# A change to a kernel

A Trainium2 kernel in raw Bass. Each change is traced through the code before it is run; then its result is given, and at the end why.

## The inputs

From the reference program:

~~~python
D_MODEL = 1024
BATCH = 1
SEQ = 512
DEPTH = 1
GRID_W = 64
CTX_LEN = 256
DN_HEADS = 4
DN_DK = 128
DN_DV = 128
DN_QK = DN_HEADS * DN_DK
DN_WIDTH = DN_HEADS * DN_DV
DN_CONV_DIM = 2 * DN_QK + DN_WIDTH
SHORT_CONV = 7
CHUNK = 64
CF_CH = 512
CF_K = 31
D_MIX = DN_WIDTH + CF_CH
OFF_Z = DN_CONV_DIM
OFF_BA = OFF_Z + DN_WIDTH
OFF_CF = OFF_BA + 4 * DN_HEADS
D_IN = OFF_CF + 2 * CF_CH
N_EXPERTS = 64
TOP_K = 6
N_GROUPS = 8
TOPK_GROUPS = 4
D_EXPERT = 256
D_SHARED = 256
ROUTED_SCALE = 2.5
MOE_BLOCK = 128
EPS = 1e-6
DEPTH_2 = 2
HEAD_DIM = 64
D_MIX_2 = D_MODEL
N_GH = 4
GROUP_W = N_GH * HEAD_DIM
IDX_HEADS = 8
IDX_DIM = 64
TOPK_MAX = 256
RET_THETA = 10000.0
GLA_DK = HEAD_DIM // 2
GLA_RANK = 16
GLA_TAU = 16.0
DIFF_DK = HEAD_DIM // 2
ROPE_THETA = 500000.0
ROPE_FRAC = 4
D_FF = 4 * D_MODEL
Q_BLOCK = 128
NEG_INF = -1e30
IN_COLS = sum(IN_SPLITS)
_drawn_inputs = setup_inputs
def setup_inputs(seed=0):
    out = dict(first_inputs(seed))
    for name, value in second_inputs(seed + 1).items():
        if name != "x":
            out[name + "_2"] = value
    return out
def setup_inputs(seed=0):
    import zlib
    import numpy as np
    out = dict(_drawn_inputs(seed))
    spreads = {}
    factors = {'c_ctx': 3.892,
     'dn_norm_g': 2.672,
     'cf_ln_g': 2.974,
     'cf_ln_b': 3.465,
     'attn_pre_g_2': 2.794,
     'attn_post_g_2': 5.723,
     'mlp_pre_g_2': 5.631,
     'mlp_post_g_2': 5.83,
     'gla_ba_2': 5.307,
     'lam_q1_2': 5.341,
     'lam_k1_2': 4.022,
     'lam_q2_2': 8.0,
     'lam_k2_2': 6.051,
     'head_norm_g_2': 5.362}
    for name, (base, spread) in spreads.items():
        noise = np.random.default_rng([zlib.crc32(name.encode()), seed]).standard_normal(out[name].shape)
        drawn = base * np.exp(spread * noise) if base else spread * noise
        out[name] = jnp.asarray(drawn.astype(out[name].dtype))
    for name, factor in factors.items():
        out[name] = (out[name] * factor).astype(out[name].dtype)
    return out
~~~

## The kernel

This version passes the check below. Parts that the changes do not touch are left out, as marked.

~~~python
from contextlib import ExitStack
import math
import numpy as np
import concourse.bass as bass
from concourse import mybir
F32 = mybir.dt.float32
I32 = mybir.dt.int32
U32 = mybir.dt.uint32
ACT = mybir.ActivationFunctionType
ALU = mybir.AluOpType
AX = mybir.AxisListType
P = 128
T = 512
NT = T // P
D = 1024
KD = D // P
EPS = 1e-6
# ... lines 18 to 20 left out
    def __init__(self, nc):
        super().__init__()
        self.nc, self.sems = nc, []
# ... lines 24 to 29 left out
    def __init__(self, ctx, nc, name):
        self.sem = nc.alloc_semaphore(name)
        ctx.sems.append(self.sem)
        self.n = self.base = 0
    def up(self, by=1):
        self.n += by
        return by
# ... lines 37 to 40 left out
class Turn:
    def __init__(self, nc, ctx, name, banks, ident):
        self.nc, self.banks, self.ident = nc, banks, ident
        self.turned, self.copied = Signal(ctx, nc, name + "_turned"), Signal(ctx, nc, name + "_copied")
    def pe(self, blocks):
        n = self.turned.n
        if n >= len(self.banks):
            self.nc.tensor.wait_ge(self.copied.sem, n - len(self.banks) + 1)
        for src, bank_cols in blocks:
            mm = self.nc.tensor.transpose(self.banks[n % len(self.banks)][0:src.shape[1], bank_cols], src,
                                          self.ident[0:src.shape[0], 0:src.shape[0]])
        mm.then_inc(self.turned.sem, self.turned.up())
    def bank(self, eng):
        n = self.copied.n
        eng.wait_ge(self.turned.sem, n + 1)
        return self.banks[n % len(self.banks)]
class Modulation:
    HALF, GROUPS = 256, 4
    def __init__(self, nc, ctx, name, jobs, slots, acc, rows, bank, ones, out):
        self.nc, self.slots, self.acc, self.rows = nc, slots, acc, rows
        self.bank, self.ones, self.out = bank, ones, out
        self.halves = [(w.rearrange("(k p) n -> p k n", p=P)[:, :, c:c + self.HALF], cond)
                       for w, cond in jobs for c in range(0, w.shape[1], self.HALF)]
        self.tiles = len(self.halves) // 2
        self.loaded = [Signal(ctx, nc, f"{name}_loaded{r}") for r in range(len(slots))]
        self.step, self.scaled, self.reduced, self.copied = (
            Signal(ctx, nc, f"{name}_{s}") for s in ("step", "scaled", "reduced", "copied"))
        self.stored = [Signal(ctx, nc, f"{name}_stored{r}") for r in range(2)]
        self.given, self.product, self.copy = 0, 0, 0
# ... lines 70 to 108 left out
    def pe(self):
        n = self.product
        self.product += 1
        pe = self.nc.tensor
        pe.wait_ge(self.scaled.sem, 2 * (n + 1))
        if n >= 1:
            pe.wait_ge(self.copied.sem, n)
        width = 512 // self.GROUPS
        for g in range(self.GROUPS):
            mm = pe.matmul(self.bank[32 * g:32 * g + 1, 0:width], self.ones, self.acc[n % 2][:, g * width:(g + 1) * width], start=True, stop=True)
        mm.then_inc(self.reduced.sem, self.reduced.up())
# ... lines 120 to 131 left out
    def wait_stored(self, eng):
        for r in range(2):
            eng.wait_ge(self.stored[r].sem, 16 * (self.tiles // 2))
class RowModulation:
    COLS, GROUPS = 512, 4
    def __init__(self, nc, ctx, name, jobs, slots, rows, out):
        self.nc, self.slots, self.rows, self.out = nc, slots, rows, out
        self.parts = [(w.rearrange("(k p) n -> p k n", p=P)[:, :, c:c + self.COLS], cond)
                      for w, cond in jobs for c in range(0, w.shape[1], self.COLS)]
        self.tiles = len(self.parts)
        self.loaded = [Signal(ctx, nc, f"{name}_loaded{r}") for r in range(len(slots))]
        self.product, self.copied = Signal(ctx, nc, f"{name}_product"), Signal(ctx, nc, f"{name}_copied")
        self.stored = [Signal(ctx, nc, f"{name}_stored{r}") for r in range(2)]
# ... lines 145 to 149 left out
    def pe(self, bank, half):
        n, pe, depth, width = self.product.n, self.nc.tensor, len(self.slots), self.COLS // self.GROUPS
        w, cond = self.slots[n % depth], self.parts[n][1]
        if half == 0:
            pe.wait_ge(self.loaded[n % depth].sem, 16 * (n // depth + 1))
            if n >= 1:
                pe.wait_ge(self.copied.sem, n)
        for k in range(half * KD // 2, (half + 1) * KD // 2):
            for g in range(self.GROUPS):
                mm = pe.matmul(bank[32 * g:32 * g + 1, 0:width], cond[:, k:k + 1], w[:, k, g * width:(g + 1) * width],
                               start=k == 0, stop=k == KD - 1)
        if half == 1:
            mm.then_inc(self.product.sem, self.product.up())
# ... lines 163 to 172 left out
    def wait_stored(self, eng):
        for r in range(2):
            eng.wait_ge(self.stored[r].sem, 16 * (self.tiles // 2))
NC_ = 256
NCT = NC_ // P
TA = NC_ + T
NTA = TA // P
# ... lines 180 to 190 left out
TILE_AT = ((0, 1, 2, 3, 4, 5), (1, 0, 5, 4, 3, 2))
AK_ID, AK_TRI, AK_BLK, AK_HALF, AK_ONE, AK_EYE = (n * P for n in (0, 1, 3, 4, 6, 7))
AK_LOWER, AK_LEVEL = AK_EYE + CH_, AK_EYE + CH_ + P
AK_COLS = AK_LEVEL + INV * P
def mixer_constants():
# ... lines 196 to 210 left out
    for l in range(INV):
        blk, half = i >> (l + 1), (i >> l) & 1
        low = (blk[:, None] == blk[None]) & (half[:, None] == 1) & (half[None] == 0)
        for d in range(2):
# ... lines 215 to 221 stand in the diff
            return ctx.enter_context(nc.sbuf_tensor(f"{name}_a", [parts, cols], dt))
        def sig(name):
            return Signal(ctx, nc, f"{name}_a")
        CBW = TA + 4 * PAD
        COW = CBW - 2 * PAD
        AR = sb("arena", KD * TA + H1 * TA + 2 * CBW + 2 * COW)
        ring = sb("ring", 2 * 4096)
        K = sb("consts", AK_COLS)
        QK = sb("kT_qT", H1 * TA + H1 * T)
        TOK = sb("tok", 2 * NTA * 512)
        Z = sb("z", NT * 512)
        CFO = sb("cf_o", 8 * T + NT * 512)
        SQ = sb("squares", 2 * TA)
# ... lines 235 to 237 left out
        VR, VC = SQ, sb("vcols", 2 * P)
        MC = sb("modcols", 32)
        S = sb("small", 512)
        NG, LG, LB = sb("norm_g", P), sb("ln_g", 512), sb("ln_b", 512)
        PS = ctx.enter_context(nc.psum_tensor("ps_a", [P, 8, 512], F32))
# ... lines 243 to 245 left out
        x3 = part(X, 0, NT * D, a=NT)
        c3 = part(Z, 0, NCT * D, a=NCT)
        xn = part(TOK, 0, NTA * D, a=NTA)
        hT = part(AR, 0, KD * TA, a=KD)
# ... lines 250 to 258 left out
        ident, ones = part(K, AK_ID, P), part(K, AK_ONE, P)
# ... lines 260 to 264 left out
        ms, rs = S[:, 0:8], S[:, 8:16]
# ... lines 266 to 268 left out
        own_v, own_a, own_g = sig("dve"), sig("act"), sig("pool")
        minus_half = S[:, 472:488]
# ... lines 271 to 288 left out
        before = [max([m for m in range(n) if slot_of[m] == slot_of[n]], default=None) for n in range(len(tiles))]
# ... lines 290 to 313 left out
        ld_ident, ld_const, ld_x, ld_ctx, ld_vec, ld_gate, ld_bc = (sig(n) for n in ("ld_ident", "ld_const", "ld_x", "ld_ctx", "ld_vec", "ld_gate", "ld_bc"))
# ... lines 315 to 339 left out
        vec_turned, vec_cols, silu_e, silu = sig("vec_turned"), sig("vec_cols"), sig("silu_e"), sig("silu")
# ... lines 341 to 361 left out
        mod_mm, mod_rows, mod_turned, mod_cols = sig("mod_mm"), sig("mod_rows"), sig("mod_turned"), sig("mod_cols")
# ... lines 363 to 402 left out
        sq, c_sq, rs_s, x_norm, c_norm = sig("sq"), sig("c_sq"), sig("rs"), sig("xn"), sig("cn")
# ... lines 404 to 464 left out
        later = RowModulation(nc, ctx, "later_a", [(w_mod[:, 2 * D:6 * D], csc[:, 0:8]), (mod_w_2, csc2)],
                           [ring[:, r * 4096:(r + 1) * 4096].rearrange("p (k n) -> p k n", k=KD) for r in (1, 0)],
                           [SQ[:, 1088 + r * P:1088 + (r + 1) * P] for r in range(2)], mod_later)
# ... lines 468 to 806 left out
        def both(a):
            return a.rearrange("p (d h w) -> p d h w", d=2, h=4)
# ... lines 809 to 815 left out
        LAST = NTA - 1
# ... lines 817 to 1182 left out
        w_mm, w_fin = sig("w_mm"), sig("w_fin")
# ... lines 1184 to 1198 left out
        def heads_dve():
# ... lines 1200 to 1209 left out
            for t in range(NT):
                for half in range(2):
# ... lines 1212 to 1217 left out
                    dve_.tensor_tensor(x3[:, t, c_], x3[:, t, c_], tmp, ALU.add).then_inc(w_fin.sem, w_fin.up())
        def heads_out_act(k):
            turn = cturn_h if k >= 4 else dturn_h
            b = turn.bank(act_)
            act_.activation(heT[:, k, :], b, ACT.Copy).then_inc(turn.copied.sem, turn.copied.up())
        def heads_turn_pe(k):
            turn, src = (cturn_h, cft) if k >= 4 else (dturn_h, o3)
            turn.pe([(src[:, t, (k % 4) * P:(k % 4 + 1) * P], slice(t * P, (t + 1) * P)) for t in range(NT)])
# ... lines 1226 to 1228 left out
        def heads_pool():
            early, late = osum[:, 4:12], osum.rearrange("p (t h) -> p t h", h=4)[:, 0:NT:3, :]
            for n, r in enumerate((early, late)):
                half = minus_half[:, 0:8]
                if n == 1:
                    half = half.rearrange("p (t h) -> p t h", h=4)
                pool_.wait_ge(on_sq.sem, 2 * (n + 1))
# ... lines 1236 to 1241 stand in the diff
            w[1] = slot(taken[0])
# ... lines 1243 to 1254 left out
            for n in range(2 * NT):
                if n >= 4:
                    pe_.wait_ge(w_fin.sem, n - 3)
# ... lines 1258 to 1262 left out
        def _(sp):
            loads_sp(sp)
            for n in range(len(tiles)):
                if n == FIRST_IN + 1 + len(MOD_SHIFT):
                    rows_sp(sp)
                    sp.dma_start(K[:, AK_TRI:AK_COLS], consts[:, AK_TRI:AK_COLS]).then_inc(ld_const.sem, ld_const.up(16))
                if n == len(tiles) - 2:
                    sp.wait_ge(w_used.sem, 10)
                    later.load(sp, 0)
                    sp.wait_ge(z_mm.sem, NT)
                    for m in range(1, later.tiles):
                        later.load(sp, m)
                    sp.wait_ge(later.product.sem, later.tiles)
# ... lines 1276 to 1278 left out
            for r in range(2):
# ... lines 1280 to 1289 stand in the diff
            pe_.wait_ge(silu.sem, 1)
# ... lines 1291 to 1308 left out
        def _(act):
# ... lines 1310 to 1330 left out
            gates_out_act()
# ... lines 1332 to 1337 stand in the diff
            cond_dve()
# ... lines 1339 to 1363 left out
N_BIG, LOOPED, UNROLL, N_EARLY = 16, 2, 2, 3
# ... lines 1365 to 1367 left out
N_HUGE = 2
# ... lines 1369 to 1378 left out
BK_EARLY, BK_FIRST, BK_DEST = BK_STEPS + 4, BK_STEPS + 4 + NE, BK_STEPS + 5 + NE
# ... lines 1380 to 1382 left out
def moe_constants():
# ... lines 1384 to 1397 left out
    for t in range(NT):
# ... lines 1399 to 1405 stand in the diff
    with Scope(nc) as ctx:
        def sb(name, cols, parts=P, dt=F32):
            return ctx.enter_context(nc.sbuf_tensor(f"{name}_m", [parts, cols], dt))
        def sig(name):
# ... lines 1410 to 1421 stand in the diff
        R = [sb(f"route{i}", NT * NE) for i in range(7)]
# ... lines 1423 to 1433 left out
        PS = ctx.enter_context(nc.psum_tensor("ps_m", [P, 8, 512], F32))
# ... lines 1435 to 1445 stand in the diff
        dn_cols = [W[:, r * 6144 + 4096:(r + 1) * 6144] for r in range(3)] + [XN[:, 0:2048], XN[:, 2048:4096]]
        gu_w = [c.rearrange("p (m k n) -> p k m n", k=KD, m=2) for c in gu_cols]
# ... lines 1448 to 1522 stand in the diff
        scores, sel, keepf, mask, wd, t1, t2 = [r[:, :] for r in R]
        def v3(a, n=NE):
            return a.rearrange("p (t e) -> p t e", e=n)
        def router_pe():
            pe_.wait_ge(ld_rw.sem, 32)
            for t in range(NT):
                for k in range(KD):
                    mm = pe_.matmul(PS[:, 0, t * NE:(t + 1) * NE], hT[:, k, t * P:(t + 1) * P], rw[:, k, :], start=k == 0, stop=k == KD - 1)
            mm.then_inc(ro_mm.sem, ro_mm.up())
        def router_act():
            act_.wait_ge(ro_mm.sem, 1)
            act_.activation(scores, PS[:, 0, 0:NT * NE], ACT.Exp, scale=-1.0).then_inc(ro_e.sem, ro_e.up())
        def router_dve():
# ... lines 1536 to 1544 left out
            for n in range(NT * GROUPS):
                V.max(R4[:, n * 8:n * 8 + 8], sel[:, n * 8:n * 8 + 8]).then_inc(own_v.sem, own_v.up())
# ... lines 1547 to 1592 left out
        cnt, above_n, ties, rank, big, cap, base, tmp, extra, nob, upto, jump, before, huge, behind = [CB[0:NE, n:n + 1] for n in range(15)]
        order_p = PS[:, 6, 64:64 + NE]
        base_row, cap_row, jump_row = [RS[:, n * NE:(n + 1) * NE].rearrange("p (o e) -> p o e", o=1).to_broadcast([P, NT, NE]) for n in range(3)]
        def ranks_dve():
# ... lines 1597 to 1603 left out
            V.scalar_tensor_tensor(JK[0:NE, NE:2 * NE], PS[0:NE, 0, 0:NE], cnt, K[0:NE, BK_ELOWER:BK_ELOWER + NE], ALU.is_equal, ALU.mult,
                                   accum_out=ties).then_inc(own_v.sem, own_v.up())
# ... lines 1606 to 1702 left out
        def weights_dve():
# ... lines 1704 to 1707 left out
            V.tensor_reduce(above, v3(wd), AX.X, ALU.add).then_inc(own_v.sem, own_v.up())
# ... lines 1709 to 1715 left out
        def picked_dve(t):
            V = dve_
            for k in range(TOP6):
# ... lines 1719 to 1721 left out
                V.scalar_tensor_tensor(o, sel[:, t * NE:(t + 1) * NE], SL[:, t * 8 + k:t * 8 + k + 1], wd[:, t * NE:(t + 1) * NE],
                                       ALU.is_equal, ALU.mult, accum_out=WK[:, t * 8 + k:t * 8 + k + 1]).then_inc(own_v.sem, own_v.up())
            V.wait_ge(own_v.sem, own_v.n)
        hot_part = [XN[:, t * TOP6 * P:(t + 1) * TOP6 * P].rearrange("p (k n) -> p k n", k=TOP6) for t in range(NT)]
        hot_block = [[GT[:, (t * TOP6 + k) * NBLK:(t * TOP6 + k + 1) * NBLK] for k in range(TOP6)] for t in range(NT)]
        def counts_pe():
            pe_.wait_ge(ro_mask.sem, 1)
            early = K[:, BK_EARLY:BK_EARLY + NE]
            pe_.matmul(PS[:, 0, 0:NE], ones, early, start=True, stop=False)
            for j in range(NT):
                pe_.matmul(PS[:, 0, 0:NE], ones, mask[:, j * NE:(j + 1) * NE], start=False, stop=j == NT - 1)
            pe_.matmul(PS[0:NE, 0, NE:NE + 1], early, ones[:, 0:1], start=True, stop=False)
# ... lines 1734 to 1738 left out
                    mm = pe_.matmul(PS[:, 1, t * NE:(t + 1) * NE], strict if j == t else ones, mask[:, j * NE:(j + 1) * NE], start=j == 0, stop=j == t)
# ... lines 1740 to 1746 stand in the diff
            pe_.wait_ge(ro_rows.sem, 1)
# ... lines 1748 to 1759 left out
        def shared_pe(c, m, k0=0, k1=KD):
            pe_.wait_ge(ld_sh.sem, 16 * 2)
            for k in range(k0, k1):
                mm = pe_.matmul(PS[:, 2 + 2 * c + m, :], shw[:, k, m, c * P:(c + 1) * P], hT[:, k, :], start=k == 0, stop=k == KD - 1)
            if m == 1 and k1 == KD:
                mm.then_inc(sg_mm.sem, sg_mm.up())
        def shared_down_pe(n):
            t, half = n // 2, n % 2
            if n == 0:
                pe_.wait_ge(sg_a.sem, 2)
                pe_.wait_ge(ld_shd.sem, 32)
# ... lines 1771 to 1779 left out
        def shared_down_act(n):
            act_.wait_ge(sd_mm.sem, n + 1)
            act_.activation(SH[:, n * 512:(n + 1) * 512], PS[:, 6 + n % 2, :], ACT.Copy).then_inc(sd_ev.sem, sd_ev.up())
# ... lines 1783 to 1788 left out
        x_mm, x_ev, gu_mm, gu_silu, gu_a, at_mm, at_ev, dn_mm, dn_done, dn_ev_a, dn_ev_v = (
            sig(n) for n in ("x_mm", "x_ev", "gu_mm", "gu_silu", "gu_a", "at_mm", "at_ev", "dn_mm", "dn_done", "dn_ev_a", "dn_ev_v"))
        padded, y_all = sig("padded"), sig("y_all")
        hg = [GT[:, i * D:(i + 1) * D].rearrange("p (k s) -> p k s", k=KD) for i in range(2)]
        block_of, experts_of, resident = [], [], []
        def single_passes(r):
            both = N_EARLY <= r < N_EARLY + N_HUGE
# ... lines 1796 to 1986 left out
        def pe_blocks():
# ... lines 1988 to 2018 left out
            down_pe(N_STATIC + 1, slots_of[N_STATIC + 1], [n + static_loads[loop_slot[1]]], n * UNROLL + (N_STATIC - 1))
# ... lines 2020 to 2026 stand in the diff
        def out_act(ring, done, before):
# ... lines 2028 to 2030 left out
            act_.activation(YB[:, ring * D:ring * D + 512], PS[:, 4, :], ACT.Copy).then_inc(dn_ev_a.sem, 1)
        def act_blocks():
# ... lines 2033 to 2054 left out
            for ring in range(RING_IO):
                if ring in loop_ring:
                    act_.wait_ge(y_stored[ring].sem, n * 16 + 16 * static_rows[ring])
                    act_.wait_ge(ga_loaded[ring].sem, n * 16 + 16 * (static_rows[ring] + 1))
                else:
                    act_.wait_ge(y_stored[ring].sem, 16 * static_rows[ring])
# ... lines 2061 to 2067 stand in the diff
                dve_.wait_ge(at_mm.sem, done)
            dve_.tensor_tensor(SA[:, DE:2 * DE], SA[:, 0:DE], PS[:, 2, DE:2 * DE], ALU.mult).then_inc(gu_a.sem, 1)
# ... lines 2070 to 2074 left out
        def copy_a_dve(s, done):
            dve_.wait_ge(at_mm.sem, done + 1)
            dve_.tensor_copy(AT[:, (s % 2) * DE:(s % 2 + 1) * DE], PS[:, 3, 0:DE]).then_inc(at_ev.sem, 1)
# ... lines 2078 to 2109 left out
        def diag_dve(t):
            if t == 0:
                dve_.wait_ge(sd_mm.sem, 2 * NT)
            for k in range(N_PE):
                dve_.tensor_scalar(diag[t][k], ident, WK[:, t * 8 + k:t * 8 + k + 1], None, ALU.mult).then_inc(diags.sem, diags.up())
        def combine_sp(sp):
            for dst, src in first_vectors:
                sp.dma_start(dst, src).then_inc(vectors_loaded.sem, vectors_loaded.up(16))
            sp.wait_ge(sd_mm.sem, 2 * NT)
            sp.dma_start(GB, gate_row.to_broadcast([P, D])).then_inc(rows_back.sem, rows_back.up(16))
            sp.dma_start(GF, g_final.rearrange("(a n) -> a n", a=1).to_broadcast([P, D])).then_inc(rows_back.sem, rows_back.up(16))
            sp.wait_ge(gu_mm.sem, freed_by[X_LAST] + 1)
            sp.dma_start(x3, x_rows.rearrange("(t p) d -> p t d", p=P)).then_inc(x_back.sem, x_back.up(16))
            sp.wait_ge(dn_done.sem, XN_FREE + 1)
            sp.dma_start(tile_dst, tile_src).then_inc(tile_loaded.sem, tile_loaded.up(16))
            sp.wait_ge(y_all.sem, 1)
            rows = y_rows.rearrange("(t p k) d -> t p k d", p=P, k=8)
            for t in range(NT):
# ... lines 2128 to 2134 stand in the diff
                dve_.wait_ge(own_v.sem, own_v.n)
# ... lines 2136 to 2139 left out
            for t in range(NT):
                dve_.tensor_tensor(x3[:, t, :], x3[:, t, :], sh3[:, t, :], ALU.add).then_inc(own_v.sem, own_v.up())
        block = ctx.enter_context(nc.Block())
        @block.sync
        def _(sp):
# ... lines 2145 to 2153 stand in the diff
                n = src.shape[0]
                sp.dma_start(dst[:, 0:n], src.rearrange("(a n) -> a n", a=1).to_broadcast([P, n])).then_inc(landed.sem, landed.up(16))
# ... lines 2156 to 2162 stand in the diff
            sp.dma_start(gate_row, GB[0:1, :]).then_inc(gate_out.sem, gate_out.up(16))
# ... lines 2164 to 2167 left out
        def _(pool):
            pool.memset(minus_half, -0.5).then_inc(own_g.sem, own_g.up())
# ... lines 2170 to 2172 left out
            pool_blocks()
# ... lines 2174 to 2207 stand in the diff
            ranks_dve()
# ... lines 2209 to 2218 left out
CH = 64
# ... lines 2220 to 2241 left out
def layer_constants():
# ... lines 2243 to 2245 left out
        blk, half = i >> (l + 1), (i >> l) & 1
        c[:, K_MASK + l * P:K_MASK + (l + 1) * P] = (blk[:, None] == blk[None]) & (half[:, None] != half[None])
    q = np.arange(T)
    for h in range(L2_HEADS):
# ... lines 2250 to 2252 left out
        later = (q[None] // CH) > (i[:, None] // CH)
        val = np.where(same, g ** np.abs(dist), np.where(later, g ** np.maximum(dist, 0), 0.0))
        c[:, K_D + h * T:K_D + (h + 1) * T] = val * HD ** -0.5
    f32 = np.float32
    for o, half, theta in ((0, 32, 10000.0), (32, 8, 500000.0)):
# ... lines 2258 to 2264 left out
def vector_rows(VR, p, mod, c_2):
# ... lines 2266 to 2271 stand in the diff
        self.HT, self.PN, self.GR = sb("hT", KD * T), sb("pT_notsel", 4096), sb("gates", D)
        self.AR, self.ring = sb("arena", PW * NT + 12 * T), sb("ring", (RING - 1) * 8 * 512)
        self.GL = sb("gla", 3 * T)
        self.GF = self.GL[:, 0:D]
# ... lines 2276 to 2282 stand in the diff
    with Scope(nc) as ctx:
        signals = []
        def sb(name, cols, parts=P, dt=F32):
            return ctx.enter_context(nc.sbuf_tensor(f"{name}_l", [parts, cols], dt))
        def sig(name):
            signals.append(Signal(ctx, nc, f"{name}_l"))
            return signals[-1]
        HT, AR, ring, PN, GR, GL, GF, yk, diag = kept.HT, kept.AR, kept.ring, kept.PN, kept.GR, kept.GL, kept.GF, kept.yk, kept.diag
        SM = sb("work", 2048)
        K = sb("consts", K_COLS)
# ... lines 2293 to 2299 stand in the diff
        POS = sb("pos", NT, dt=I32)
        PS = ctx.enter_context(nc.psum_tensor("ps_l", [P, 8, 512], F32))
        x3 = X[:, :].rearrange("p (t d) -> p t d", t=NT)
        hT = HT[:, :].rearrange("p (k t) -> p k t", k=KD)
        proj = AR[:, 0:PW * NT].rearrange("p (t c) -> p t c", t=NT)
        TB = AR[:, PW * NT:PW * NT + 12 * T].rearrange("p (b t) -> p b t", b=12)
        xn = PN[:, :].rearrange("p (t d) -> p t d", t=NT)
        fT = AR[:, 0:NFF * T].rearrange("p (m t) -> p m t", m=NFF)
        spare = AR[:, NFF * T:]
# ... lines 2309 to 2313 left out
        ident = unit[:, :]
# ... lines 2315 to 2322 left out
        ms_b, ms_n, rs_b, rs_n = S[:, 0:8], S[:, 8:12], S[:, 12:16], first_rs
        mx, sumc, rec = S[:, 24:32], S[:, 32:40], S[:, 40:48]
        lam = S[:, 88:92]
        gl8 = S[:, 96:104]
        top = S[:, 104:112]
        csc, cse = S[:, 120:128], S[:, 128:136]
        posf = S[:, 136:140]
# ... lines 2330 to 2336 stand in the diff
        own_v = own_dve[0]
# ... lines 2338 to 2352 left out
        ctx.sems += [first_loaded.sem] + [y.sem for y in y_low + y_high]
# ... lines 2354 to 2373 left out
        ld_angle, ld_const, ld_pos, ld_row, ld_gate = (sig(n) for n in ("ld_angle", "ld_const", "ld_pos", "ld_row", "ld_gate"))
# ... lines 2375 to 2386 left out
        def gate_sp(sp, l, g):
            p, mod = params[l], mods[l]
# ... lines 2389 to 2399 left out
        vec_turned, vec_cols, silu_e, silu = sig("vec_turned"), sig("vec_cols"), sig("silu_e"), sig("silu")
        mod_cols, gates_ready = sig("mod_cols"), sig("gates_ready")
# ... lines 2402 to 2490 left out
        class Normed:
            def __init__(self, name, scale, shift):
                self.sq, self.var, self.rs, self.xn, self.turned, self.low, self.high = (
                    sig(f"{name}_{s}") for s in ("sq", "var", "rs", "xn", "turned", "low", "high"))
                self.scale, self.shift = scale, shift
            def squares(self, t, ready=None, value=None):
                if ready is not None:
                    act_.wait_ge(ready.sem, value)
                act_.activation(SM[:, 1024:2048], x3[:, t, :], ACT.Square, scale=1.0 / math.sqrt(D),
                                accum_out=ms_n[:, t:t + 1]).then_inc(self.sq.sem, self.sq.up())
# ... lines 2501 to 2513 left out
            def pe(self, t):
                pe_.wait_ge(self.xn.sem, self.xn.at(t + 1))
                for half in range(2):
                    for k in range(4):
                        c = (4 * half + k) * P
                        mm = pe_.transpose(PS[:, 2 * t + half, k * P:(k + 1) * P], xn[:, t, c:c + P], ident)
                    mm.then_inc(self.turned.sem, self.turned.up())
# ... lines 2521 to 2541 left out
            def __init__(self, name, g):
                self.g = g
                self.mm, self.sq, self.sum, self.rs, self.added = (sig(name + s) for s in ("_mm", "_sq", "_sum", "_rs", "_added"))
# ... lines 2545 to 3206 left out
        AHEAD = 4
# ... lines 3208 to 4070 left out
        def sync_program(sp):
            for n in range(len(tiles)):
# ... lines 4073 to 4085 left out
                if l >= 1 and r == 2:
                    sp.wait_ge(back2.added.sem, NT * l)
                    gate_sp(sp, l, 0)
                    sp.dma_start(K[:, K_MASK:K_INV], consts[:, K_MASK:K_INV]).then_inc(ld_const.sem, ld_const.up(16))
# ... lines 4090 to 4097 left out
            for t in range(NT):
                sp.wait_ge(back2.added.sem, NT * (NL - 1) + t + 1)
                sp.dma_start(x_out[t * P:(t + 1) * P, :], x3[:, t, :]).then_inc(stored.sem, stored.up(16))
# ... lines 4101 to 4123 left out
def program(nc, a, out, consts_a, consts_b, consts_c):
    with ExitStack() as ctx:
# ... lines 4126 to 4141 stand in the diff
        y_low, y_high = [[Signal(ctx, nc, f"{name}{t}") for t in range(NT)] for name in ("y_low", "y_high")]
        WK = ctx.enter_context(nc.sbuf_tensor("slotw", [P, NT * 8], F32))
        kept = Kept(lambda name, cols: ctx.enter_context(nc.sbuf_tensor(name, [P, cols], F32)))
        first_tile = params[0]["w_in"].rearrange("(k p) n -> p k n", p=P)[:, :, SEGS[0][0]:SEGS[0][1]]
        early_tile = early[:, 0:KD * (SEGS[0][1] - SEGS[0][0])].rearrange("p (k n) -> p k n", k=KD)
# ... lines 4147 to 4155 stand in the diff
    nc = bacc.Bacc("TRN2", target_bir_lowering=False, num_devices=1)
# ... lines 4157 to 4163 left out
~~~

## The check

Each version is built for the chip and then run in the instruction-level simulator with its race detector on. The run must end, and the outputs must be finite and agree with the reference within bounds. A version can fail by a data race, a semaphore race, a deadlock, NaN or inf, wrong values, a read of memory that it has not written, or a refusal by the build. The simulator fills memory that was never written with NaN and refuses most reads of bytes that still belong to an earlier tile.

## Change 1, to the kernel above

~~~diff
--- before.py
+++ after.py
@@ -215,7 +215,7 @@
             c[:, AK_LEVEL + l * P + d * CH_:AK_LEVEL + l * P + (d + 1) * CH_] = chunks(low.T if (d == 0) == (l == 0) else low)
     return c
 def mixers(nc, X, x_in, c, ctx_in, c_ctx, w_mod, b_mod, g_mix, w_in, w_out, conv_w, a_log, dt_bias, norm_g,
-           cf_w, cf_b, cf_ln_g, cf_ln_b, c_2, mod_w_2, mod_later, consts):
+           cf_w, cf_b, cf_ln_g, cf_ln_b, c_2, mod_w_2, mod_later, consts, g_ffn, consts_next, unit, front):
     pe_, act_, dve_, pool_ = nc.tensor, nc.scalar, nc.vector, nc.gpsimd
     with Scope(nc) as ctx:
         def sb(name, cols, parts=P, dt=F32):
@@ -1236,6 +1236,34 @@
                 pool_.tensor_scalar(r, r, 1.0 / P, EPS, ALU.mult, ALU.add).then_inc(own_g.sem, own_g.up())
                 pool_.wait_ge(own_g.sem, own_g.n)
                 pool_.tensor_tensor(r, r, half, ALU.pow).then_inc(on_rs.sem, on_rs.up())
+        front_loaded, front_sq, front_ready = sig("front_loaded"), sig("front_sq"), sig("front_ready")
+        N_FRONT = 16 * 11
+        def front_sp(sp):
+            later.wait_stored(sp)
+            rows_ = (mod_later[D:2 * D], b_mod[3 * D:4 * D], mod_later[2 * D:3 * D], b_mod[4 * D:5 * D], g_ffn)
+            for v, row in enumerate(rows_):
+                for o, src in enumerate((row.rearrange("(k p) -> p k", p=P), row.rearrange("(p k) -> p k", p=P))):
+                    sp.dma_start(front.vectors[:, v, o, :], src, allow_slow_non_contiguous=True).then_inc(front_loaded.sem, front_loaded.up(16))
+            sp.dma_start(unit[:, :], consts_next[:, 0:P]).then_inc(front_loaded.sem, front_loaded.up(16))
+        def front_act():
+            for t in range(NT - 1):
+                act_.wait_ge(w_fin.sem, 2 * (t + 1))
+                act_.activation(Z[:, 0:D], x3[:, t, :], ACT.Square, accum_out=front.ms[:, t:t + 1]).then_inc(front_sq.sem, front_sq.up())
+                act_.wait_ge(front_sq.sem, front_sq.n)
+        def front_pool():
+            pool_.wait_ge(front_loaded.sem, N_FRONT)
+            for v in (0, 2):
+                pool_.tensor_tensor(front.both(v), front.both(v), front.both(v + 1), ALU.add).then_inc(own_g.sem, own_g.up())
+            pool_.wait_ge(own_g.sem, own_g.n)
+            pool_.tensor_scalar(front.both(2), front.both(2), 1.0, None, ALU.add).then_inc(own_g.sem, own_g.up())
+            pool_.wait_ge(own_g.sem, own_g.n)
+            pool_.tensor_tensor(front.both(2), front.both(2), front.both(4), ALU.mult).then_inc(own_g.sem, own_g.up())
+            pool_.wait_ge(front_sq.sem, NT - 1)
+            early = front.rs[:, 0:NT - 1]
+            pool_.tensor_scalar(early, front.ms[:, 0:NT - 1], 1.0 / D, EPS, ALU.mult, ALU.add).then_inc(own_g.sem, own_g.up())
+            pool_.wait_ge(own_g.sem, own_g.n)
+            pool_.tensor_tensor(early, early, minus_half[:, 0:NT - 1], ALU.pow).then_inc(front_ready.sem, front_ready.up())
+            pool_.wait_ge(front_ready.sem, 1)
         def heads_pe():
             w = [take(), None]
             pe_.wait_ge(w_loaded[slot_of[taken[0]]].sem, 16 * loads_of(taken[0]))
@@ -1280,10 +1308,12 @@
                 sp.wait_ge(later.stored[r].sem, 16)
             for dst, src in ((GB, mod_later[0:D]), (GBB, b_mod[2 * D:3 * D])):
                 sp.dma_start(dst[:, :], src.rearrange("(a n) -> a n", a=1).to_broadcast([P, D])).then_inc(ld_gate.sem, ld_gate.up(16))
+            front_sp(sp)
         @block.gpsimd
         def _(pool):
             root_pool()
             heads_pool()
+            front_pool()
         @block.tensor
         def _(pe):
             cond_pe()
@@ -1332,6 +1362,7 @@
             z_act((2, 3))
             delta_act()
             heads_act()
+            front_act()
             later.wait_stored(act)
         @block.vector
         def _(dve):
@@ -1399,7 +1430,7 @@
         c[:, BK_DEST + t * TOP6:BK_DEST + (t + 1) * TOP6] = (t * P + i[:, None]) * 8 + np.arange(TOP6)[None] - EMPTY
     return c
 def moe(nc, X, mod, b_mod, g_ffn, router_w, router_bias, w_gate, w_up, w_down, s_gate, s_up, s_down,
-        g_final, consts, XN, tile_src, tile_dst, tile_loaded, first_vectors, vectors_loaded, unit, kept, WK, y_low, y_high):
+        g_final, consts, XN, tile_src, tile_dst, tile_loaded, first_vectors, vectors_loaded, unit, front, kept, WK, y_low, y_high):
     pe_, act_, dve_, pool_ = nc.tensor, nc.scalar, nc.vector, nc.gpsimd
     h_rows = nc.dram_tensor("h_rows", [T, D], F32).ap()
     y_rows = nc.dram_tensor("y_rows", [T * 8, D], F32).ap()
@@ -1410,12 +1441,11 @@
             return Signal(ctx, nc, f"{name}_m")
         HT, SH, W, GY, SAS = kept.HT, kept.PN, kept.AR[:, 0:3 * 6144], kept.ring[:, 0:2 * RING_IO * D], kept.ring[:, 2 * RING_IO * D:8192]
         GB, GF = kept.GR[:, :], kept.GF
-        R4, VC, MC, AT = [kept.AR[:, a:b] for a, b in zip(kept.LEFT, kept.LEFT[1:])]
+        R4, AT = kept.AR[:, kept.LEFT[0]:kept.LEFT[1]], kept.AR[:, kept.LEFT[3]:kept.LEFT[4]]
         RW = kept.GL[:, D:D + KD * NE]
         GA, YB = GY[:, 0:RING_IO * D], GY[:, RING_IO * D:2 * RING_IO * D]
         GT = sb("gatheredT", 2 * D)
         K = sb("consts", BK_COLS)
-        VR = sb("vrows", P)
         S = sb("small", 64)
         SA = sb("silu", 2 * DE)
         RB = sb("rbias", NE)
@@ -1435,11 +1465,10 @@
         x3 = X[:, :].rearrange("p (t d) -> p t d", t=NT)
         sh3 = SH[:, :].rearrange("p (t d) -> p t d", t=NT)
         xn = XN[:, :].rearrange("p (t d) -> p t d", t=NT)
-        SQV = HT[:, 2 * D:4 * D]
         hT = HT[:, :].rearrange("p (k t) -> p k t", k=KD)
         rw = RW[:, :].rearrange("p (k e) -> p k e", k=KD)
         ident, strict, ones = K[:, BK_ID:BK_ID + P], K[:, BK_STRICT:BK_STRICT + P], K[:, BK_ONES:BK_ONES + P]
-        ms, rs = S[:, 0:8], S[:, 8:12]
+        ms, rs = front.ms, front.rs
         minus_half = S[:, 40:44]
         own_v, own_a, own_g = sig("dve"), sig("act"), sig("pool")
         gu_cols = [W[:, r * 6144:r * 6144 + 4096] for r in range(3)] + [X[:, :], HT[:, :]]
@@ -1448,75 +1477,48 @@
         dn_w = [c.rearrange("p (k n) -> p k n", k=2) for c in dn_cols]
         row_k = [GA[:, r * D:(r + 1) * D].rearrange("p (q k) -> p k q", k=KD) for r in range(RING_IO)]
         act_k = SA[:, DE:2 * DE].rearrange("p (q k) -> p k q", k=2)
-        ld_const, ld_vec, ld_row, ld_rw, ld_sh, ld_shd = (sig(n) for n in ("ld_const", "ld_vec", "ld_row", "ld_rw", "ld_sh", "ld_shd"))
+        ld_const, ld_row, ld_rw, ld_sh, ld_shd = (sig(n) for n in ("ld_const", "ld_row", "ld_rw", "ld_sh", "ld_shd"))
         x_out_s, gate_out, rows_back, x_back = (sig(n) for n in ("x_out", "gate_out", "rows_back", "x_back"))
         x_rows, gate_row = nc.dram_tensor("x_rows_m", [T, D], F32).ap(), nc.dram_tensor("gate_row_m", [1, D], F32).ap()
         w_loaded = [sig(f"w_loaded{r}") for r in range(W_SLOTS)]
         dn_loaded = [sig(f"dn_loaded{r}") for r in range(W_SLOTS)]
-        vec_turned, vec_cols, mod_cols, gb_ready = sig("vec_turned"), sig("vec_cols"), sig("mod_cols"), sig("gb_ready")
-        def vec_pe():
-            pe_.wait_ge(ld_const.sem, 16)
-            pe_.wait_ge(ld_vec.sem, 16 * 3)
-            pe_.transpose(PS[:, 0, 0:40], VR[0:40, :], ident[0:40, 0:40]).then_inc(vec_turned.sem, vec_turned.up())
-        def mod_dve():
-            dve_.wait_ge(vec_turned.sem, 1)
-            dve_.tensor_copy(VC[:, 0:40], PS[:, 0, 0:40]).then_inc(vec_cols.sem, vec_cols.up())
-            dve_.wait_ge(vec_cols.sem, 1)
-            dve_.tensor_tensor(MC[:, :], VC[:, 24:40], VC[:, 0:16], ALU.add).then_inc(own_v.sem, own_v.up())
-            dve_.wait_ge(own_v.sem, own_v.n)
-            dve_.scalar_tensor_tensor(MC[:, 8:16], MC[:, 8:16], 1.0, VC[:, 16:24], ALU.add, ALU.mult).then_inc(mod_cols.sem, mod_cols.up())
+        gb_ready = sig("gb_ready")
         def gate_dve():
             dve_.wait_ge(ld_row.sem, 16 * 2)
             dve_.tensor_tensor(GB[:, :], GB[:, :], GT[:, 0:D], ALU.add).then_inc(gb_ready.sem, gb_ready.up())
-        sq, rs_s, xn_s = sig("sq"), sig("rs"), sig("xn")
-        sq_v, xn_a = sig("sq_v"), sig("xn_a")
-        eturn = Turn(nc, ctx, "even_m", [PS[:, b, :] for b in (6, 7)], ident)
-        oturn = Turn(nc, ctx, "odd_m", [PS[:, b, :] for b in (4, 5)], ident)
-        rturn = Turn(nc, ctx, "rows_m", [PS[:, b, :] for b in (6, 7)], ident)
+        sq, rs_s, xn_s, xn_a = sig("sq"), sig("rs"), sig("xn"), sig("xn_a")
+        eturn = Turn(nc, ctx, "even_m", [PS[:, b, :] for b in (6, 7)], unit[:, :])
+        oturn = Turn(nc, ctx, "odd_m", [PS[:, b, :] for b in (4, 5)], unit[:, :])
         rows_stored = sig("rows_stored")
+        LAST = NT - 1
         def norm_act():
-            for t in range(2):
-                act_.activation(HT[:, t * D:(t + 1) * D], x3[:, t, :], ACT.Square, accum_out=ms[:, t:t + 1]).then_inc(sq.sem, sq.up())
-            act_.wait_ge(rs_s.sem, 1)
-            for t in range(2, NT):
-                act_.activation(xn[:, t, :], x3[:, t, :], ACT.Copy, scale=rs[:, t:t + 1]).then_inc(xn_a.sem, xn_a.up())
-            act_.wait_ge(mod_cols.sem, 1)
+            act_.activation(HT[:, LAST * D:(LAST + 1) * D], x3[:, LAST, :], ACT.Square, accum_out=ms[:, LAST:LAST + 1]).then_inc(sq.sem, sq.up())
+            act_.activation(xn[:, 2, :], x3[:, 2, :], ACT.Copy, scale=rs[:, 2:3]).then_inc(xn_a.sem, xn_a.up())
             for k in range(1, KD, 2):
                 bank = oturn.bank(act_)
-                act_.activation(hT[:, k, :], bank, ACT.Identity, scale=MC[:, 8 + k:9 + k], bias=MC[:, k:k + 1]).then_inc(oturn.copied.sem, oturn.copied.up())
-        def rows_act():
-            for n in range(2 * NT):
-                bank = rturn.bank(act_)
-                act_.activation(XN[:, n * 512:(n + 1) * 512], bank, ACT.Copy).then_inc(rturn.copied.sem, rturn.copied.up())
+                act_.activation(hT[:, k, :], bank, ACT.Identity, scale=front.scale(k), bias=front.shift(k)).then_inc(oturn.copied.sem, oturn.copied.up())
         def norm_pool():
-            pool_.wait_ge(sq.sem, 2)
-            pool_.wait_ge(sq_v.sem, 2)
-            pool_.tensor_scalar(rs, ms[:, 0:NT], 1.0 / D, EPS, ALU.mult, ALU.add).then_inc(own_g.sem, own_g.up())
+            r = rs[:, LAST:LAST + 1]
+            pool_.wait_ge(sq.sem, 1)
+            pool_.tensor_scalar(r, ms[:, LAST:LAST + 1], 1.0 / D, EPS, ALU.mult, ALU.add).then_inc(own_g.sem, own_g.up())
             pool_.wait_ge(own_g.sem, own_g.n)
-            pool_.tensor_tensor(rs, rs, minus_half, ALU.pow).then_inc(rs_s.sem, rs_s.up())
-        def squares_dve():
-            for t in range(2, NT):
-                dve_.tensor_tensor_reduce(SQV[:, (t - 2) * D:(t - 1) * D], x3[:, t, :], x3[:, t, :], 1.0, 0.0, ALU.mult, ALU.add,
-                                          ms[:, t:t + 1]).then_inc(sq_v.sem, sq_v.up())
+            pool_.tensor_tensor(r, r, minus_half[:, 0:1], ALU.pow).then_inc(rs_s.sem, rs_s.up())
         def norm_dve():
-            dve_.wait_ge(rs_s.sem, 1)
-            for t in range(2):
+            for t in (0, 1, LAST):
+                if t == LAST:
+                    dve_.wait_ge(rs_s.sem, 1)
                 dve_.tensor_scalar(xn[:, t, :], x3[:, t, :], rs[:, t:t + 1], None, ALU.mult).then_inc(xn_s.sem, xn_s.up())
-            dve_.wait_ge(mod_cols.sem, 1)
             for k in range(0, KD, 2):
                 bank = eturn.bank(dve_)
-                dve_.tensor_scalar(hT[:, k, :], bank, MC[:, 8 + k:9 + k], MC[:, k:k + 1], ALU.mult, ALU.add).then_inc(eturn.copied.sem, eturn.copied.up())
+                dve_.tensor_scalar(hT[:, k, :], bank, front.scale(k), front.shift(k), ALU.mult, ALU.add).then_inc(eturn.copied.sem, eturn.copied.up())
         def norm_pe():
             pe_.wait_ge(xn_s.sem, 2)
-            pe_.wait_ge(xn_a.sem, 2)
+            pe_.wait_ge(xn_a.sem, 1)
+            pe_.wait_ge(xn_s.sem, 3)
             for k in range(KD):
                 (oturn if k % 2 else eturn).pe([(xn[:, t, k * P:(k + 1) * P], slice(t * P, (t + 1) * P)) for t in range(NT)])
             pe_.wait_ge(eturn.copied.sem, KD // 2)
             pe_.wait_ge(oturn.copied.sem, KD // 2)
-        def rows_pe(a, b):
-            for n in range(a, b):
-                t, half = n // 2, n % 2
-                rturn.pe([(hT[:, 4 * half + j, t * P:(t + 1) * P], slice(j * P, (j + 1) * P)) for j in range(4)])
         ro_mm, ro_e, ro_mask, ro_cnt, ro_pos, ro_rank, ro_order, ro_nob, ro_before, ro_rows, ro_spread, ro_passes, ro_count, ro_hot, ro_tab, ro_table = (
             sig(n) for n in ("ro_mm", "ro_e", "ro_mask", "ro_cnt", "ro_pos", "ro_rank", "ro_order", "ro_nob", "ro_before", "ro_rows", "ro_spread",
                              "ro_passes", "ro_count", "ro_hot", "ro_tab", "ro_table"))
@@ -1740,7 +1742,6 @@
             mm.then_inc(ro_pos.sem, ro_pos.up())
         def ranks_pe():
             pe_.wait_ge(ro_rank.sem, 1)
-            pe_.wait_ge(rturn.copied.sem, 2 * NT)
             pe_.matmul(order_p, ones[0:NE, :], OR[0:NE, :], start=True, stop=True).then_inc(ro_order.sem, ro_order.up())
             pe_.wait_ge(ro_nob.sem, 1)
             pe_.matmul(PS[0:NE, 6, 0:1], strict[0:NE, 0:NE], nob, start=True, stop=True).then_inc(ro_before.sem, ro_before.up())
@@ -2020,7 +2021,9 @@
             pe_.wait_ge(x_ev.sem, n * (2 * UNROLL) + (2 * N_STATIC + 2))
         def copy_x_act(s, done):
             act_.wait_ge(x_mm.sem, done + 1)
-            act_.activation(GT[:, (s % 2) * D:(s % 2) * D + 512], PS[:, 0, :], ACT.Copy).then_inc(x_ev.sem, 1)
+            for k in range(KD // 2):
+                ins = act_.activation(hg[s % 2][:, k, :], PS[:, 0, k * P:(k + 1) * P], ACT.Identity, scale=front.row_scale(k), bias=front.row_shift(k))
+            ins.then_inc(x_ev.sem, 1)
         def silu_act(done):
             act_.wait_ge(gu_mm.sem, done + 1)
             act_.activation(SA[:, 0:DE], PS[:, 2, 0:DE], ACT.Silu).then_inc(gu_silu.sem, 1)
@@ -2061,7 +2064,9 @@
             act_.activation(S[:, 61:62], S[:, 0:1], ACT.Copy).then_inc(y_all.sem, y_all.up())
         def copy_x_dve(s, done):
             dve_.wait_ge(x_mm.sem, done + 1)
-            dve_.tensor_copy(GT[:, (s % 2) * D + 512:(s % 2) * D + 1024], PS[:, 1, :]).then_inc(x_ev.sem, 1)
+            for k in range(KD // 2, KD):
+                ins = dve_.tensor_scalar(hg[s % 2][:, k, :], PS[:, 1, (k - 4) * P:(k - 3) * P], front.row_scale(k), front.row_shift(k), ALU.mult, ALU.add)
+            ins.then_inc(x_ev.sem, 1)
         def gated_dve(s, done):
             dve_.wait_ge(gu_silu.sem, done + 1)
             if s > 0:
@@ -2128,7 +2133,6 @@
                 sp.dma_start(yk[t][:, 0:Y_CUT, :], rows[t, :, 0:Y_CUT, :]).then_inc(y_low[t].sem, y_low[t].up(16))
                 sp.dma_start(yk[t][:, Y_CUT:TOP6, :], rows[t, :, Y_CUT:TOP6, :]).then_inc(y_high[t].sem, y_high[t].up(16))
         def combine_dve():
-            dve_.tensor_copy(unit[:, :], ident).then_inc(own_v.sem, own_v.up())
             dve_.wait_ge(sd_ev.sem, 2 * NT)
             dve_.wait_ge(rows_back.sem, 16 * 2)
             def step():
@@ -2145,9 +2149,6 @@
             def cols(w, a, b):
                 return w.rearrange("(k p) n -> p k n", p=P)[:, :, a:b]
             sp.dma_start(K[:, :], consts).then_inc(ld_const.sem, ld_const.up(16))
-            sp.dma_start(VR[0:16, :], b_mod[3 * D:5 * D].rearrange("(r p) -> r p", p=P)).then_inc(ld_vec.sem, ld_vec.up(16))
-            sp.dma_start(VR[16:24, :], g_ffn.rearrange("(r p) -> r p", p=P)).then_inc(ld_vec.sem, ld_vec.up(16))
-            sp.dma_start(VR[24:40, :], mod[0:2 * D].rearrange("(r p) -> r p", p=P)).then_inc(ld_vec.sem, ld_vec.up(16))
             sp.dma_start(rw, router_w.rearrange("(k p) e -> p k e", p=P)).then_inc(ld_rw.sem, ld_rw.up(16))
             for dst, src, landed in ((RB, router_bias, ld_rw), (GB, mod[2 * D:3 * D], ld_row),
                                      (GT, b_mod[5 * D:6 * D], ld_row)):
@@ -2156,7 +2157,8 @@
             for m, w in enumerate((s_gate, s_up)):
                 sp.dma_start(shw[:, :, m, :], w.rearrange("(k p) n -> p k n", p=P)).then_inc(ld_sh.sem, ld_sh.up(16))
             sp_early(sp)
-            sp.wait_ge(rturn.copied.sem, 2 * NT)
+            sp.wait_ge(xn_s.sem, 3)
+            sp.wait_ge(xn_a.sem, 1)
             sp.dma_start(h_rows.rearrange("(t p) d -> p t d", p=P), xn).then_inc(rows_stored.sem, rows_stored.up(16))
             sp.dma_start(x_rows.rearrange("(t p) d -> p t d", p=P), x3).then_inc(x_out_s.sem, x_out_s.up(16))
             sp.wait_ge(gb_ready.sem, 1)
@@ -2174,34 +2176,29 @@
             pool.drain()
         @block.tensor
         def _(pe):
-            vec_pe()
             norm_pe()
             router_pe()
-            rows_pe(0, 2)
             shared_pe(0, 0)
-            rows_pe(2, 2 * NT)
-            shared_pe(0, 1, 0, 4)
+            shared_pe(0, 1, 0, 6)
             counts_pe()
             ranks_pe()
-            shared_pe(0, 1, 4)
-            shared_pe(1, 0, 0, 4)
+            shared_pe(0, 1, 6)
+            shared_pe(1, 0)
             for t in range(NT):
                 table_pe(t)
-                shared_pe(1, 0, 4 + t, 5 + t)
-            shared_pe(1, 1)
+                if t + 2 < NT:
+                    shared_pe(1, 1, t, t + 1)
+            shared_pe(1, 1, NT - 2)
             pe.wait_ge(ro_table.sem, 1)
             pe_blocks()
         @block.scalar
         def _(act):
             norm_act()
             router_act()
-            rows_act()
             shared_silu_act()
             act_blocks()
         @block.vector
         def _(dve):
-            squares_dve()
-            mod_dve()
             norm_dve()
             gate_dve()
             router_dve()
@@ -2266,6 +2263,22 @@
     rows = ((R_MODB, p["mod_b"][0:2 * D]), (R_MODB + 16, p["mod_b"][3 * D:5 * D]), (R_MOD, mod[0:2 * D]), (R_MOD + 16, mod[3 * D:5 * D]),
             (R_PRE1, p["pre1_g"]), (R_PRE2, p["pre2_g"]), (R_C, c_2), (R_BA, p["ba"]), (R_HN, p["hn_g"]))
     return [(VR[r0:r0 + src.shape[0] // P, :], src.rearrange("(r p) -> r p", p=P)) for r0, src in rows]
+class Front:
+    COLS = 5 * 2 * KD + 2 * NT
+    def __init__(self, tensor):
+        self.all = tensor[:, :]
+        self.vectors = tensor[:, 0:10 * KD].rearrange("p (v o k) -> p v o k", v=5, o=2)
+        self.ms, self.rs = tensor[:, 10 * KD:10 * KD + NT], tensor[:, 10 * KD + NT:10 * KD + 2 * NT]
+    def both(self, v):
+        return self.vectors[:, v, :, :]
+    def shift(self, k):
+        return self.vectors[:, 0, 0, k:k + 1]
+    def scale(self, k):
+        return self.vectors[:, 2, 0, k:k + 1]
+    def row_shift(self, k):
+        return self.vectors[:, 0, 1, k:k + 1]
+    def row_scale(self, k):
+        return self.vectors[:, 2, 1, k:k + 1]
 class Kept:
     LEFT = (18432, 18688, 18752, 18768, 19280)
     def __init__(self, sb):
@@ -2276,7 +2289,7 @@
         rows = [self.ring[:, 0:6144]] + [self.AR[:, n * 6144:(n + 1) * 6144] for n in range(3)]
         self.yk = [r.rearrange("p (k d) -> p k d", k=TOP6) for r in rows]
         self.diag = [[self.ring[:, 6144 + (t * N_PE + k) * P:6144 + (t * N_PE + k + 1) * P] for k in range(N_PE)] for t in range(NT)]
-def layers(nc, X, x_out, c_2, positions, mods, next_mod_w, params, consts, first_ring, first_loaded, unit, VR, ld_vec, first_rs,
+def layers(nc, X, x_out, c_2, positions, mods, next_mod_w, params, consts, first_ring, first_loaded, unit, front, VR, ld_vec, first_rs,
            kept, WK, y_low, y_high):
     pe_, act_, dve_, pool_ = nc.tensor, nc.scalar, nc.vector, nc.gpsimd
     NL = len(params)
@@ -2293,7 +2306,7 @@
         CS = sb("cossin", 2 * NT * NFREQ)
         VC = sb("vcols", R_ALL)
         MC = sb("modcols", 32)
-        S = sb("small", 304)
+        S = sb("small", 240)
         WA = sb("wa2", P)
         LR = sb("lamrows", P)
         RS = sb("ropework", 256)
@@ -2330,7 +2343,7 @@
         wis = S[:, 144:176].rearrange("p (t h) -> p t h", t=NT)
         ones_col = S[:, 200:201]
         minus_half = S[:, 208:224]
-        var = [S[:, 240 + 16 * g:256 + 16 * g] for g in range(4)]
+        var = [front.all[:, 16 * g:16 + 16 * g] for g in range(4)]
         states = [proj[:, c // 2, at(A_QI) + (c % 2) * 256:at(A_QI) + (c % 2) * 256 + 256] for c in range(8)]
         slog = proj[:, 0, at(A_QI):at(A_QI) + T]
         own_dve, own_a, own_g = [sig(f"dve{l}") for l in range(NL)], sig("act"), sig("pool")
@@ -4126,16 +4139,17 @@
         X = ctx.enter_context(nc.sbuf_tensor("x", [P, NT * D], F32))
         mod_later = nc.dram_tensor("mod_later", [10 * D], F32).ap()
         mod_next = nc.dram_tensor("mod_next", [6 * D], F32).ap()
+        unit = ctx.enter_context(nc.sbuf_tensor("unit", [P, P], F32))
+        front = Front(ctx.enter_context(nc.sbuf_tensor("front", [P, Front.COLS], F32)))
         mixers(nc, X, a["x"][0], a["c"][0], a["ctx"][0], a["c_ctx"], a["w_mod"][0], a["b_mod"][0], a["g_mix"][0], a["w_in"][0],
                a["w_out"][0], a["dn_conv_w"][0], a["dn_a_log"][0], a["dn_dt_bias"][0], a["dn_norm_g"][0], a["cf_dw_w"][0],
                a["cf_dw_b"][0], a["cf_ln_g"][0], a["cf_ln_b"][0],
-               a["c_2"][0], a["mod_w_2"][0], mod_later, consts_a)
+               a["c_2"][0], a["mod_w_2"][0], mod_later, consts_a, a["g_ffn"][0], consts_b, unit, front)
         params = [dict(zip(NAMES, [a[name + "_2"][l] for name in (
             "mod_b", "attn_post_g", "mlp_post_g", "attn_pre_g", "mlp_pre_g", "w_in", "gla_wa2", "gla_ba",
             "lam_q1", "lam_k1", "lam_q2", "lam_k2", "head_norm_g", "w_out", "mlp_w1", "mlp_w2")])) for l in range(2)]
         early = ctx.enter_context(nc.sbuf_tensor("early", [P, 4096], F32))
         first_rows = ctx.enter_context(nc.sbuf_tensor("first_rows", [P, P], F32))
-        unit = ctx.enter_context(nc.sbuf_tensor("unit", [P, P], F32))
         first_rs = ctx.enter_context(nc.sbuf_tensor("first_rs", [P, NT], F32))
         ctx.sems = []
         early_loaded, vectors_loaded = Signal(ctx, nc, "early_loaded"), Signal(ctx, nc, "vectors_loaded")
@@ -4147,9 +4161,9 @@
         moe(nc, X, mod_later[D:4 * D], a["b_mod"][0], a["g_ffn"][0], a["router_w"][0], a["router_bias"][0],
             a["exp_w_gate"][0], a["exp_w_up"][0], a["exp_w_down"][0], a["sh_w_gate"][0], a["sh_w_up"][0], a["sh_w_down"][0],
             a["g_final"], consts_b, early, first_tile, early_tile, early_loaded,
-            vector_rows(first_rows, params[0], mod_later[4 * D:], a["c_2"][0]), vectors_loaded, unit, kept, WK, y_low, y_high)
+            vector_rows(first_rows, params[0], mod_later[4 * D:], a["c_2"][0]), vectors_loaded, unit, front, kept, WK, y_low, y_high)
         layers(nc, X, out[0], a["c_2"][0], a["positions_2"][0], (mod_later[4 * D:], mod_next), a["mod_w_2"][1], params, consts_c, early, early_loaded,
-               unit, first_rows, vectors_loaded, first_rs, kept, WK, y_low, y_high)
+               unit, front, first_rows, vectors_loaded, first_rs, kept, WK, y_low, y_high)
 def kernel(**inputs):
     import concourse.bacc as bacc
     from concourse.bass_utils import run_bass_kernel_spmd
~~~

### Trace

1. The diff in order.
   - `mixers` gains `g_ffn`, `consts_next`, `unit`, `front`.
   - New `front_sp`, `front_act` and `front_pool` load five vectors in two layouts, load `unit`, compute three mean squares and form rs for them; they use `front_loaded`, `front_sq`, `front_ready` and scratch `Z[:, 0:D]`.
   - `moe` loses `VR`, `VC`, `MC`, `SQV`, `ld_vec`, `vec_pe`, `mod_dve`, `squares_dve`, `rturn`, `rows_pe` and `rows_act`. `norm_*` now treats only the last tile's rs.
   - `ranks_pe` loses the `rturn` wait.
   - `copy_x_act` and `copy_x_dve` apply scale and shift.
   - `combine_dve` loses its copy into `unit`.
   - SP loses three loads and waits for `xn_s`/`xn_a` before storing rows.
   - The PE program is reordered.
   - `Front` is added, `layers` places `var` in it and `S` shrinks; `program` allocates earlier.

2. Count in `front_sp`: 5 rows x 2 layouts + `unit` = 11 DMAs, 176 = `N_FRONT`. `mod_later[0:4*D]` holds products of `w_mod[:, 2D:6D]`, so `[D:2D]` pairs with `b_mod[3D:4D]` (shift) and `[2D:3D]` with `b_mod[4D:5D]` (scale). Pool forms v0+v1 and v2+v3, waits, adds 1, waits, multiplies by v4. The last multiply is covered by the later `wait_ge(own_g.sem, own_g.n)`. The formula equals the removed `mod_dve`.

3. Is `mod_later` complete when read? `later.tiles` = 8 + 12 = 20, so `wait_stored` demands 160 on each of two semaphores, a full count. That is ordered. The DMAs all end before Pool leaves the block, since Pool waits for 176.

4. `front_act`: t=0 waits `w_fin` 2, t=1 waits 4, t=2 waits 6, and `w_fin` rises once per half, so tile t is whole. Each Square into `Z[:, 0:D]` is followed by a wait on `front_sq`. Could `Z` still be read? The output projection needs the transposed heads of all tiles, so the gate's readers should lie before `w_fin`. Whether `tmp` overlaps Z stands in left-out lines.

5. `Front` layout: vectors take 80 columns, ms 80..83, rs 84..87, total 88. Pool writes rs[0:3] in the mixers; `norm_pool` writes rs[3] after `sq` 1. `norm_dve` reads rs 0 and 1 at once and waits `rs_s` for the last; ACT reads rs 2. All are written first. `var` takes columns 0..63 in the later scope, where the MoE no longer reads them.

6. Is the row layout right? `row_k` is `"p (q k) -> p k q"`, so transposing slice k leaves element q*8+k on partition q. `"(p k) -> p k"` gives exactly that vector element. Bank 0 holds k 0..3, bank 1 holds k 4..7 with offset (k-4)*P. `hg[s % 2][:, k, :]` covers the same 1024 GT columns as before. Scale and bias are `[P, 1]` SBUF operands, legal on both engines, and ACT and DVE may read PSUM. The single increment rides on the last of four instructions; the Trainium skill's TensorE page calls ScalarE and VectorE queues strict FIFO, which does not by itself state completion. Each loop's increment is attached to its last engine instruction. No printed line makes this one fail.

7. Scratch in `norm_act`: Square writes HT columns 3072..4095. DVE writes k=6 there only after sq -> rs_s -> xn_s 3 -> PE turn, and ACT writes k=7 after the same chain. `xn` is stored after `xn_s` 3 and `xn_a` 1, all four tiles. Closed.

8. PE order: `norm_pe` waits both copied counts of 4, freeing banks 4..7. `shared_pe(0,1)` takes k 0..5 then 6..7. `shared_pe(1,1)` takes k=0 at t=0, k=1 at t=1, then 2..7. Each k is done once, start and stop intact. With `rturn` gone, `order_p` in bank 6 needs only the `eturn` copies, already waited for. No cycle appears.

9. Space: the mixers grow by 128+88 columns, 864 bytes. `layers` grows by 88-64 = 24 columns, 96 bytes. Neither total can be formed from printed lines.

10. Now the waits that left with removed blocks. `vec_pe` began with `pe_.wait_ge(ld_const.sem, 16)`. SP still issues `sp.dma_start(K[:, :], consts).then_inc(ld_const.sem, ...)` in the MoE. Who waits for it now? `norm_pe` uses `unit[:, :]`, so it needs nothing from K. `router_pe` waits `ld_rw` 32 only. `shared_pe` waits `ld_sh`.

11. `counts_pe` waits `ro_mask` 1 and then runs `pe_.matmul(PS[:, 0, 0:NE], ones, early, ...)`. Both `ones` and `early` are slices of K. `ro_mask` comes from DVE, whose printed chain is norm, gate (`ld_row`), router (ACT's `ro_e`). Formerly DVE and ACT inherited the constants through `vec_turned` and `mod_cols`; both are gone.

12. Does another load's semaphore order K? `ld_rw`, `ld_row` and `ld_sh` belong to later DMAs issued by SP. The Trainium skill's DMA page says that completion is not FIFO per issuing engine, so this trace does not take their full counts as proof about K. SP's `xn_s`/`xn_a` waits do not cover it either. No block barrier lies between the K load and `counts_pe`.

13. Could a left-out line hold a `ld_const` wait ahead of `counts_pe`, for example in `router_dve`? Those lines are not printed. The diff adds none, and `unit` covers only the identity columns, not `ones`, `strict` or `early`. In time the K load probably lands long before the router ends, so values would look right; a missing edge is what the race detector would see.

14. Forecast: layouts, counts and PSUM reuse hold. The fault to be expected is the unordered pair of K's DMA write and PE's constant reads in `counts_pe`, independent of the values. The reservation is an unseen surviving wait on `ld_const`. A data race is the likeliest report.

Verdict before the run: it fails with a data race (chance of passing: 35 in 100).

### Result

The version read memory that it had not written, or went out of bounds.

~~~text
RuntimeError: Attempt to read data for sbuf tensor small_m (id: 40) accessed memory that's potentially conflicting with
  - gateb_a (line 222, 
~~~

## Trying a fix

The message, cut after its first conflict, says that a read of `small_m` met bytes still held by `gateb_a` of the mixers. `small_m` is the MoE's `S`. Before the change, `ms` was `S[:, 0:8]`, so `norm_act` wrote column 0. The changed line `ms, rs = front.ms, front.rs` took that writer away, while the copy that raises `y_all` still reads `S[:, 0:1]`. Of the printed uses, `minus_half` is set by a memset and column 61 is only written, so column 0 is the likely read. A repair can give column 0 a first write ordered before ACT's copy. A Pool memset in `norm_pool` does so, and serves any left-out dummy read too. Likewise, removing `vec_pe` lost the `ld_const` wait of steps 10 to 13; `norm_pe` regains it.

~~~diff
--- before.py
+++ after.py
@@ -1500,4 +1500,5 @@
         def norm_pool():
             r = rs[:, LAST:LAST + 1]
+            pool_.memset(S[:, 0:1], 0.0).then_inc(own_g.sem, own_g.up())
             pool_.wait_ge(sq.sem, 1)
             pool_.tensor_scalar(r, ms[:, LAST:LAST + 1], 1.0 / D, EPS, ALU.mult, ALU.add).then_inc(own_g.sem, own_g.up())
@@ -1513,4 +1514,5 @@
                 dve_.tensor_scalar(hT[:, k, :], bank, front.scale(k), front.shift(k), ALU.mult, ALU.add).then_inc(eturn.copied.sem, eturn.copied.up())
         def norm_pe():
+            pe_.wait_ge(ld_const.sem, 16)
             pe_.wait_ge(xn_s.sem, 2)
             pe_.wait_ge(xn_a.sem, 1)
~~~

The memset is counted by `own_g.n` before the power, and the chain `rs_s`, `xn_s`, PE's turns and `oturn` carries it to ACT long before `y_all`. No space is added. Waiting for `ld_const` cannot deadlock, since SP issues that load first and unconditionally. The risks are a left-out reader of another old `S` column, a left-out wait with a fixed `own_g` count, or a later fault that this one hid. They weigh less than the printed match. Chance of passing: 80 in 100.

The patched version passed the check.

The pass confirms that giving `S[:, 0:1]` a Pool write clears the refusal; it does not identify the reader, and the patched version was not run on a chip. The memset gives the read a written value. No printed line uses the value that the Copy makes of it, so by the printed lines the program computes the same and the memset only quiets the check. The `ld_const` wait was not tested alone: it is not proven necessary, and at the head of `norm_pe` it puts transposes that use only `unit` behind the K load; the first printed use of K on PE is in `counts_pe`. Serving "any left-out dummy read" guesses at left-out lines and could hold for column 0 alone.

## Why change 1 failed

The deciding rule comes from the check's text: most reads of bytes still belonging to an earlier tile are refused. Until the change, ACT's first Square in `norm_act` wrote column 0 through `accum_out`, so the dummy Copy that raises `y_all` read a written value without a producer of its own.

On a chip the copied value would be leftover data put in column 61, while the Copy serves to raise `y_all`. No printed line reads column 61, so likely only the checker objects.

The trace in hindsight. No step visited `S` in the MoE. Step 5 followed ms and rs into `Front` and said "All are written first", checking only the new place. It did not ask who still read the old columns. The diff prints the answer: `S[:, 0:1]` stands as context just above `copy_x_dve`, in the same diff that moves `ms` away from `S[:, 0:8]`.

Steps 10 to 14 predicted a race on K because the `ld_const` wait went with `vec_pe`. The first run reported a different fault, and the patched version has the wait back. Step 13 named a left-out wait as its reservation, yet the forecast rested on the missing wait. Steps 2 and 9 hold in their counts: 11 DMAs make 176, and 216 columns of 4 bytes make 864.

To carry over. When a change moves a name such as `ms` to another buffer, search for every remaining read of the old bytes, by raw columns or through any other name or view, dummy signalling copies included, and name for each a remaining write that is ordered before it.
